# A change to a kernel

A Trainium2 kernel in raw Bass. Each change is traced through the code before it is run; then its result is given, and at the end why.

## The inputs

From the reference program:

~~~python
D_MODEL = 1024
BATCH = 1
SEQ = 1024
DEPTH = 1
HEAD_DIM = 64
Q_BLOCK = 128
CONV_WIDTH = 3
CONV_CH = 256
DSA_HEADS = 4
IDX_HEADS = 4
IDX_DIM = 64
DSA_TOPK_MAX = 256
FOX_HEADS = 4
SWA_HEADS = 4
SWA_KV_HEADS = 2
WINDOW = 128
N_BRANCH = 4
BRANCH_WIDTH = 256
D_FF = -(-8 * D_MODEL // (3 * 256)) * 256
RMS_EPS = 1e-6
N_MOD = 6
IN_SIZES = (
    CONV_CH, CONV_CH, CONV_CH,
    DSA_HEADS * HEAD_DIM, HEAD_DIM, HEAD_DIM,
    IDX_HEADS * IDX_DIM, IDX_DIM, IDX_HEADS,
    FOX_HEADS * HEAD_DIM, FOX_HEADS * HEAD_DIM, FOX_HEADS * HEAD_DIM, FOX_HEADS,
    SWA_HEADS * HEAD_DIM, SWA_KV_HEADS * HEAD_DIM, SWA_KV_HEADS * HEAD_DIM,
    N_BRANCH * D_MODEL,
)
IN_WIDTH = sum(IN_SIZES)
kernel_name = "hybrid_gated_parallel_mixers"
_drawn_inputs = setup_inputs
def setup_inputs(seed: int = 0) -> dict:
    key = jax.random.key(seed)
    ks = jax.random.split(key, 16)
    nrm = lambda k, shape, s: jax.random.normal(k, shape, jnp.float32) * s
    return {
        "x": nrm(ks[0], (BATCH, SEQ, D_MODEL), 1.0),
        "c": nrm(ks[1], (BATCH, D_MODEL), 1.0),
        "w_ada": nrm(ks[2], (DEPTH, D_MODEL, N_MOD * D_MODEL), 0.5 * D_MODEL ** -0.5),
        "b_ada": nrm(ks[3], (DEPTH, N_MOD * D_MODEL), 0.02),
        "norm_g": 1.0 + nrm(ks[4], (DEPTH, 4, D_MODEL), 0.05),
        "w_in": nrm(ks[5], (DEPTH, D_MODEL, IN_WIDTH), D_MODEL ** -0.5),
        "conv_w": nrm(ks[6], (DEPTH, CONV_WIDTH, CONV_CH), CONV_WIDTH ** -0.5),
        "fox_bias": 2.0 + nrm(ks[7], (DEPTH, FOX_HEADS), 0.5),
        "swa_sinks": nrm(ks[8], (DEPTH, SWA_HEADS), 0.5),
        "w_branch": nrm(ks[9], (DEPTH, N_BRANCH, BRANCH_WIDTH, D_MODEL), BRANCH_WIDTH ** -0.5),
        "w_o": nrm(ks[10], (DEPTH, D_MODEL, D_MODEL), D_MODEL ** -0.5),
        "w_gate": nrm(ks[11], (DEPTH, D_MODEL, D_FF), D_MODEL ** -0.5),
        "w_up": nrm(ks[12], (DEPTH, D_MODEL, D_FF), D_MODEL ** -0.5),
        "w_down": nrm(ks[13], (DEPTH, D_FF, D_MODEL), D_FF ** -0.5),
    }
def setup_inputs(seed=0):
    import zlib
    import numpy as np
    out = dict(_drawn_inputs(seed))
    spreads = {}
    factors = {'fox_bias': 2.905, 'swa_sinks': 8.0}
    for name, (base, spread) in spreads.items():
        noise = np.random.default_rng([zlib.crc32(name.encode()), seed]).standard_normal(out[name].shape)
        drawn = base * np.exp(spread * noise) if base else spread * noise
        out[name] = __import__('jax').numpy.asarray(drawn.astype(out[name].dtype))
    for name, factor in factors.items():
        out[name] = (out[name] * factor).astype(out[name].dtype)
    return out
~~~

## The kernel

This version passes the check below. Parts that the changes do not touch are left out, as marked.

~~~python
from contextlib import ExitStack, contextmanager
import concourse.bass as bass
from concourse import mybir
F32 = mybir.dt.float32
F32R = mybir.dt.float32r
BF16 = mybir.dt.bfloat16
ALU = mybir.AluOpType
ACT = mybir.ActivationFunctionType
P = 128
D = 1024
L = 1024
KT = D // P
TT = L // P
HALF = 512
HD = 64
HEADS = 4
BW = 256
BT = BW // P
FF = -(-8 * D // (3 * 256)) * 256
FT = FF // P
FG = FT // 2
TOPK = min(256, L // 4)
KB0 = TOPK // P
WINDOW = 128
EPS = 1e-6
BIG = 1e30
TAKEN = -3e38
VD, VF, VS, VWI, VFF = 0, 64, 320, 448, 452
VN = 456
T_IDX, T_CONV, T_FOX, T_SWA, T_AFS = 0, 3, 9, 13, 16
T_DSA = T_AFS + 3 * KT
T_GD = T_DSA + 3
T_WO = T_GD + KT
T_FFN = T_WO + KT
GT = (KT + BT) * P
FFN_AT = (0, 1, 3, 5)
FFN_AHEAD = ((1,), (2, 3), (4, 5), (6,))
U_FOX, U_SWA, U_DSA = 0, HEADS * TT, HEADS * TT + TT
O_FOX, O_SWA, O_DSA = 0, 2 * TT, 3 * TT
MIX0 = 1
class Order:
    def __init__(self, eng, sem):
        self.eng, self.sem, self.base, self.k = eng, sem, 0, 0
    def mark(self, ins):
        ins.then_inc(self.sem, 1)
        self.k += 1
    def wait(self):
        self.eng.wait_ge(self.sem, self.base + self.k)
    def then_wait(self, ins):
        self.mark(ins)
        self.wait()
    @contextmanager
    def loop(self, n, per):
        start = self.base + self.k
        with self.eng.Fori(0, n) as i:
            self.base, self.k = start + i * per, 0
            yield i
            assert self.k == per, (self.k, per)
        self.base, self.k = start + n * per, 0
def build(nc, x, w_z, w_v, w_gates, w_o, w_ffn, w_ada, cols, rows, per_head, consts, window_bias, distance, out):
    with ExitStack() as ctx:
        def sb(name, shape, dt=F32):
            return ctx.enter_context(nc.sbuf_tensor(name, shape, dt))
        def sem(name):
            return ctx.enter_context(nc.semaphore(name))
# ... lines 66 to 96 left out
        ps = ctx.enter_context(nc.psum_tensor("ps", [P, 8, HALF], F32))
        ya_dram = nc.dram_tensor("ya_dram", (P, BT, L), F32, kind="Internal").ap()
        mix_dram = nc.dram_tensor("mix_dram", (P, KT, L), F32, kind="Internal").ap()
# ... lines 100 to 112 left out
        sc_at, at = {}, TT * VN
# ... lines 114 to 129 left out
        def y_hi(buf):
            return y_t[:, buf, 0]
        def y_lo(buf):
            return y_t[:, buf, 1]
# ... lines 134 to 138 left out
        stacks = {T_IDX: ("q", (ys[0], ys[1]), region_c[:, 0:L]), T_IDX + 1: ("q", (ys[2], ys[3]), region_c[:, L:2 * L]),
                  T_IDX + 2: ("k", (ys[4],), ys[5]),
                  T_FOX: ("q", (stack_a[:, 0], stack_a[:, 1]), region_d[:, :]),
                  T_FOX + 1: ("q", (stack_a[:, 3], ys[0]), region_d[:, :]),
                  T_FOX + 2: ("kk", (ys[5], ys[7]), stack_a[:, 2]),
                  T_FOX + 3: ("kk", (ys[1], ys[2]), ys[3]),
# ... lines 145 to 149 left out
        def lo_halves(T):
            return 2 * sum(t < T for t in stack_order)
# ... lines 152 to 175 left out
        s_zf = sem("s_zf")
        s_z_lo = sem("s_z_lo")
        s_moved = {T: sem(f"s_moved{T}") for T in stacks if stacks[T][0] != "k"}
# ... lines 179 to 191 left out
        s_forget = sem("s_forget")
# ... lines 193 to 197 left out
        s_pt = sem("s_pt")
# ... lines 199 to 231 left out
        def group_of(u):
            kind, b, h = units[u]
            if kind == "fox":
                return O_FOX + h // 2 * TT + b, h % 2 == 0, h % 2 == 1
            if kind == "swa":
                return O_SWA + b, True, True
            return O_DSA + b, h == 0, h == HEADS - 1
        def group_bank(u):
            return ps[:, 2 + group_of(u)[0] % 2, :]
        def group_turned(u, y):
            kind, b, h = units[u]
            src = group_bank(u)[:, BW:2 * BW].rearrange("p (c n) -> p c n", c=BT)
            q = slice(b * P, (b + 1) * P)
            if kind == "fox":
                return y[:, h // 2, q], src[:, 0]
            return y[:, :, q], src
        def window_cols(ap, b):
            v = ap.rearrange("p (h n) -> p h n", h=HEADS)
            return v[:, :, P:2 * P] if b == 0 else v
        def logits_ps(u):
            return ps[:, 4 + 2 * (u % 2):6 + 2 * (u % 2), :].rearrange("p a n -> p (a n)")
        def z_dest(T, half):
            c = slice(half * HALF, (half + 1) * HALF)
            if T < T_FOX:
                return z[:, (0, 1, 2, 3, 0, 2)[T - T_CONV], c], 1.0
            if T < T_AFS:
                return z[:, T - T_SWA, c], HD ** -0.5 if T < T_SWA + 2 else 1.0
            return z[:, T - T_WO, c], 1.0
        def stack_scale(T):
            return HD ** -0.5 if stacks[T][0] == "q" and T >= T_FOX else 1.0
        def stack_parts(T):
            kind, hi, _ = stacks[T]
            return [(slice(0, P), hi[0])] if kind == "k" else list(zip(rows_of, hi))
        def score_units(n):
            every = [(b, h) for b in range(KB0, TT) for h in range(HEADS)]
            return [(i, *every[i]) for i in range(3 * n, min(3 * n + 3, len(every)))]
        def gate_tiles(T):
            return T_AFS <= T < T_DSA or T_GD <= T < T_WO
        def width(T):
            return GT if gate_tiles(T) else D
# ... lines 272 to 275 left out
        def _(sp):
# ... lines 277 to 279 left out
            def ada_load(n, chunk, k):
                if n >= 3:
                    sp.wait_ge(s_ada_used, n - 2)
                sp.dma_start(ada_raw[n % 3], w_ada[chunk, k]).then_inc(s_ada[n % 3], 16)
            def tile_load(T, src, i=0, step=0):
                if T >= 2:
                    sp.wait_ge(s_w_lo, T - 1 + i * step)
                sp.dma_start(raw[:, T % 2, 0:src.shape[-1]], src).then_inc(s_raw[T % 2], 16)
            def x_load(t):
                sp.dma_start(xs[:, t], x[t * P:(t + 1) * P, :]).then_inc(s_xt[t], 16)
# ... lines 290 to 293 left out
                    ada_load(chunk * KT + k, chunk, k)
                sp.dma_start(raw_v[:, vw_half[chunk]], w_v[:, vw_half[chunk]]).then_inc(s_rawv, 16)
            for t in range(2, TT):
                x_load(t)
            for T in range(T_AFS):
                tile_load(T, w_z[T])
                if T == T_FOX:
                    for ch in range(BT):
                        sp.wait_ge(s_conv, ch + 1)
                        sp.dma_start(ya_dram[:, ch, :], pt[ch]).then_inc(s_ya_out, 16)
            sp.wait_ge(s_moved[T_FOX + 1], 32)
            sp.dma_start(region_d[:, :], window_bias).then_inc(s_table, 16)
            sp.wait_ge(s_of, O_SWA)
            sp.wait_ge(s_ya_out, 16 * BT)
            for ch in range(BT):
                sp.dma_start(ya_back[:, ch], ya_dram[:, ch, :]).then_inc(s_ya_in, 16)
            with sp.Fori(0, 3 * KT // 2) as i:
                for j in range(2):
                    tile_load(T_AFS + j, w_gates[i * 2 + j], i, 2)
            tile_load(T_DSA, w_z[T_AFS])
            tile_load(T_DSA + 1, w_z[T_AFS + 1])
            for dt in range(KT):
                sp.wait_ge(s_mix, MIX0 + 2 * (2 * KT + dt + 1))
                sp.dma_start(mix_dram[:, dt, :], z[:, dt]).then_inc(s_spill, 16)
            sp.dma_start(region_d[:, :], distance).then_inc(s_table, 16)
            tile_load(T_DSA + 2, w_z[T_AFS + 2])
            for j in range(2):
                tile_load(T_GD + j, w_gates[3 * KT + j])
            sp.wait_ge(s_of, O_DSA + TT)
            sp.wait_ge(s_spill, 16 * KT)
            for dt in range(KT):
                sp.dma_start(z[:, dt], mix_dram[:, dt, :]).then_inc(s_refill, 16)
            for k in range(KT):
                for j in range(4):
                    ada_load(2 * KT + 4 * k + j, 2 + j, k)
                T = T_GD + 2 + k
# ... lines 330 to 349 left out
        def _(pe):
            def product(o, a_hi, a_lo, m_hi, m_lo, first, last):
                pe.matmul(o, a_hi, m_hi, start=first, stop=False)
                pe.matmul(o, a_hi, m_lo, start=False, stop=False)
                return pe.matmul(o, a_lo, m_hi, start=False, stop=last)
            def tile_half(o, slot, half, k0=0, n=KT, m_hi=h_hi, m_lo=h_lo):
                for k in range(n):
                    w = slice((k0 + k) * P, (k0 + k + 1) * P)
                    c = slice(half * HALF, (half + 1) * HALF)
                    mm = product(o, w_t[:, slot, 0, w], w_t[:, slot, 1, w], m_hi[:, k, c], m_lo[:, k, c],
                                 k == 0, k == n - 1)
                return mm
            def turn_x(t):
                pe.wait_ge(s_norm, t + 1)
                if t >= 2:
                    pe.wait_ge(s_hval, 2 * (t - 1))
                for k in range(KT):
                    mm = pe.transpose(ps[:, 2 * (t % 2) + k // 4, (k % 4) * P:(k % 4 + 1) * P],
                                      xs[:, t, k * P:(k + 1) * P], ident)
                mm.then_inc(s_ht, 1)
            def norm_x1(t):
                pe.wait_ge(s_norm, TT + t + 1)
                pe.wait_ge(s_hval, 2 * (TT + t - 1))
                for k in range(KT):
                    mm = pe.matmul(ps[:, 2 * (t % 2) + k // 4, (k % 4) * P:(k % 4 + 1) * P],
                                   x1[:, t, k * P:(k + 1) * P], diag[:, t % 2, :], start=True, stop=True)
                mm.then_inc(s_ht, 1)
# ... lines 377 to 385 left out
            def token_major(t):
                pe.wait_ge(s_h, 2 * (t + 1))
                if t >= 2:
                    pe.wait_ge(s_vn, t - 1)
                c = slice(t * P, (t + 1) * P)
                for k in range(KT):
                    if t == 0 and k == KT // 2:
                        pe.wait_ge(s_vw_lo, 2)
                    mm = product(ps[:, 4 + t % 2, 0:VN], h_hi[:, k, c], h_lo[:, k, c], vw_hi[:, k, :],
                                 vw_lo[:, k, :], k == 0, k == KT - 1)
                mm.then_inc(s_v, 1)
# ... lines 397 to 403 left out
            def z_half(T, half):
                e = 2 * T + half
                if half == 0:
                    pe.wait_ge(s_w_lo, T + 1)
                if e >= 2:
                    pe.wait_ge(s_zf, e - 1)
                if T - 1 in stacks:
                    pe.wait_ge(s_z_lo, lo_halves(T - 1) + half + 1)
                tile_half(ps[:, half, :], T % 2, half).then_inc(s_z, 1)
            def z_group(T0, n):
                for T in range(T0, T0 + n):
                    z_half(T, 0)
                    z_half(T, 1)
            def stack_product(o, Tq, Tk, head, q, k):
                i = head % 2
                _, keys, keys_lo = stacks[Tk]
                queries, hi_rows = stacks[Tq][1][i], rows_of[i]
                pe.matmul(o, queries[:, q], keys[i % len(keys)][:, k], start=True, stop=False)
                return pe.matmul(o, queries[hi_rows, q], keys_lo[hi_rows, k], start=False, stop=True)
            pe.wait_ge(s_hval, 2 * TT)
            z_group(T_IDX, T_CONV - T_IDX)
            for n in range(2 * (T_FOX - T_CONV)):
                z_half(T_CONV + n // 2, n % 2)
                for r, b, h in score_units(n):
                    if r == 0:
                        pe.wait_ge(s_z_lo, lo_halves(T_CONV))
                        pe.wait_ge(s_moved[T_IDX], 32)
                        pe.wait_ge(s_moved[T_IDX + 1], 32)
                        pe.wait_ge(s_vn, TT)
                    if r >= 2:
                        pe.wait_ge(s_relu, r - 1)
                    for c0 in range(0, (b + 1) * P, HALF):
                        c1 = min(c0 + HALF, (b + 1) * P)
                        mm = stack_product(logits_ps(r)[:, c0:c1], T_IDX + h // 2, T_IDX + 2, h,
                                           slice(b * P, (b + 1) * P), slice(c0, c1))
                    mm.then_inc(s_s, 1)
            r = HEADS * (TT - KB0)
            z_group(T_FOX, T_SWA - T_FOX)
            def forget_sums(h0):
                for j in range(2):
                    pe.wait_ge(s_fu, h0 + j + 1)
                    if h0 == 0:
                        pe.wait_ge(s_relu, r)
                    for c in range(2):
                        mm = pe.matmul(ps[:, 4 + 2 * j + c, :], minus, lg[j][:, c * HALF:(c + 1) * HALF],
                                       start=True, stop=True)
                    mm.then_inc(s_fp, 1)
            def logits(u):
                kind, b, h = units[u]
                if u >= 2:
# ... lines 454 to 476 left out
            def turn(u):
                kind, b, h = units[u]
                pe.wait_ge(s_exp, u + 1)
                if u >= 1:
                    pe.wait_ge(s_pt, u)
                blocks = [2 * hh + c for hh in range(HEADS) for c in ((0, 1) if b else (1,))] \
                    if kind == "swa" else range(b + 1)
                for c in blocks:
                    mm = pe.transpose(ps[:, c // 4, (c % 4) * P:(c % 4 + 1) * P],
                                      lg[u % 2][:, c * P:(c + 1) * P], ident)
                mm.then_inc(s_t, 1)
            def values(u):
                kind, b, h = units[u]
                g, first, last = group_of(u)
                pe.wait_ge(s_pt, u + 1)
                if first and g >= 2:
                    pe.wait_ge(s_of, g - 1)
                bank = group_bank(u)
                if kind == "swa":
                    cs = (0, 1) if b else (1,)
                    parts = [(hh, [(2 * hh + c, b - 1 + c, VS + hh // 2 * HD) for c in cs]) for hh in range(HEADS)]
                elif kind == "fox":
                    parts = [(h % 2, [(c, c, VF + h * HD) for c in range(b + 1)])]
                else:
                    parts = [(h, [(c, c, VD) for c in range(b + 1)])]
                for col, terms in parts:
                    for n, (c, block_, v0) in enumerate(terms):
                        mm = pe.matmul(bank[:, col * HD:(col + 1) * HD], pt[u % 2][:, c * P:(c + 1) * P],
                                       vn[:, block_, v0:v0 + HD], start=n == 0, stop=n == len(terms) - 1)
                mm.then_inc(s_pv, 1)
            def turn_out(u):
                g, _, last = group_of(u)
                if not last:
                    return
                pe.wait_ge(s_y_tok, g + 1)
                for c in range(1 if units[u][0] == "fox" else BT):
                    mm = pe.transpose(group_bank(u)[:, BW + c * P:BW + (c + 1) * P],
                                      y_tok[g % 2][:, c * P:(c + 1) * P], ident)
                mm.then_inc(s_turned, 1)
            def attention(u0, n):
                end = u0 + n
                logits(u0)
                logits(u0 + 1)
                for u in range(u0, end):
                    if u + 2 < end:
                        logits(u + 2)
                    turn(u)
                    if u - 2 >= u0:
                        turn_out(u - 2)
                    if u > u0:
                        values(u - 1)
                turn_out(end - 2)
                values(end - 1)
                turn_out(end - 1)
            forget_sums(0)
            pe.wait_ge(s_forget, 2)
            pe.wait_ge(s_z_lo, lo_halves(T_SWA))
            for T in (T_FOX, T_FOX + 2):
                pe.wait_ge(s_moved[T], 32)
            attention(U_FOX, 2 * TT)
            for T in (T_FOX + 1, T_FOX + 3):
                pe.wait_ge(s_moved[T], 32)
            forget_sums(2)
            pe.wait_ge(s_forget, 4)
            attention(U_FOX + 2 * TT, 2 * TT)
            pe.wait_ge(s_pt, U_SWA)
            z_group(T_SWA, T_AFS - T_SWA)
            pe.wait_ge(s_zf, 2 * T_AFS)
            attention(U_SWA, TT)
            pe.wait_ge(s_pt, U_DSA)
            pe.wait_ge(s_of, O_DSA)
            def gate_pairs(T0, buf):
                with pe.Fori(0, KT // 2) as i:
                    for j in range(2):
                        pe.wait_ge(s_w_lo, i * 2 + (T0 + j + 1))
                        for half in range(2):
                            pe.wait_ge(s_zf, i * 4 + (2 * (T0 + j) + half - 1))
                            slot = (T0 + j) % 2
                            tile_half(ps[:, half, :], slot, half)
                            tile_half(ps[:, 2 + half, :], slot, half, KT, BT, y_hi(buf), y_lo(buf)) \
                                .then_inc(s_z, 1)
# ... lines 558 to 562 left out
            z_group(T_DSA, T_GD - T_DSA)
            pe.wait_ge(s_z_lo, lo_halves(T_GD))
            for T in (T_DSA, T_DSA + 1):
                pe.wait_ge(s_moved[T], 32)
            attention(U_DSA, HEADS * TT)
            pe.wait_ge(s_pt, U_DSA + HEADS * TT)
            pe.wait_ge(s_of, O_DSA + TT)
            gate_pairs(T_GD, 1)
            pe.wait_ge(s_ada_used, 6 * KT)
            for j, chunk in ((0, 0), (1, 3)):
                for c in range(2):
                    mm = pe.matmul(ps[:, 4 + 2 * j + c, :], ones, ada_sum2[:, chunk, c * HALF:(c + 1) * HALF],
                                   start=True, stop=True)
            pe.wait_ge(s_zf, 2 * T_WO)
            for c in range(2):
                for k in range(KT):
# ... lines 579 to 582 left out
            z_group(T_WO, KT)
            pe.wait_ge(s_zf, 2 * T_FFN)
            pe.wait_ge(s_mod, 4)
            def turn_o(t):
                if t >= 1:
                    pe.wait_ge(s_x1, t)
                for k in range(KT):
                    mm = pe.transpose(ps[:, 4 + k // 4, (k % 4) * P:(k % 4 + 1) * P],
                                      z[:, k, t * P:(t + 1) * P], ident)
                mm.then_inc(s_ot, 1)
# ... lines 593 to 621 left out
        def _(act):
            order = Order(act, act_order)
            def split_hi(T, i=0, step=0, n=None):
                act.wait_ge(s_raw[T % 2], 16 * (T // 2 + 1) + i * (8 * step))
                if T >= 2:
                    act.wait_ge(s_z, 2 * (T - 1) + i * (2 * step))
                n = n or width(T)
                act.activation(w_t[:, T % 2, 0, 0:n], raw[:, T % 2, 0:n], ACT.Copy).then_inc(s_w_hi, 1)
            def z_half(T, half):
# ... lines 631 to 633 left out
                if T in stacks:
# ... lines 635 to 639 left out
                    for rows_, dst in stack_parts(T):
                        ins = act.activation(dst[rows_, c], ps[rows_, half, :], ACT.Copy, scale=stack_scale(T))
                    ins.then_inc(s_zf, 1)
                    return
                if T == T_CONV + 4 and half == 0:
# ... lines 645 to 647 left out
                dst, scale = z_dest(T, half)
                act.activation(dst, ps[:, half, :], ACT.Copy, scale=scale).then_inc(s_zf, 1)
            def z_group(T0, n):
                for T in range(T0, T0 + n):
                    z_half(T, 0)
                    z_half(T, 1)
            def h_hi_part(v):
                act.wait_ge(s_hval, v + 1)
                t, kh = (v // 2) % TT, v % 2
                act.activation(h_hi[:, 4 * kh:4 * kh + 4, t * P:(t + 1) * P],
                               h_tmp[:, kh * HALF:(kh + 1) * HALF].rearrange("p (k n) -> p k n", k=4),
                               ACT.Copy).then_inc(s_h_hi, 1)
            def square_sum(src, col, bank=6):
                order.then_wait(act.activation(ps[:, bank:bank + 2, :].rearrange("p a n -> p (a n)"), src, ACT.Square,
                                               accum_out=stat[:, col:col + 1]))
            def roots(c0, c1, s):
                act.activation(root[:, c0:c1], stat[:, c0:c1], ACT.Sqrt, scale=1.0 / D,
                               bias=eps[:, 0:1]).then_inc(s, 1)
# ... lines 666 to 668 left out
            def vw_hi_half(i):
                act.wait_ge(s_rawv, 16 * (i + 1))
                act.activation(vw_hi_flat[:, vw_half[i]], raw_v[:, vw_half[i]], ACT.Copy).then_inc(s_vw_hi, 1)
            def x_root(t):
                act.wait_ge(s_xt[t], 16)
                square_sum(xs[:, t], t)
                roots(t, t + 1, s_root)
            def v_out(t):
                act.wait_ge(s_v, t + 1)
                act.activation(vn[:, t, :], ps[:, 4 + t % 2, 0:VN], ACT.Copy).then_inc(s_vn, 1)
# ... lines 679 to 707 left out
            def group_hi(u):
                g, _, last = group_of(u)
                if not last or units[u][0] == "swa":
                    return
                act.wait_ge(s_turned, g + 1)
                dst, src = group_turned(u, y_hi(1))
                act.activation(dst, src, ACT.Copy).then_inc(s_o_hi, 1)
            def exponentials(u):
# ... lines 716 to 727 left out
                else:
                    w = lg[s][:, 0:(b + 1) * P]
                    col = h % 2 if kind == "fox" else h
                    act.activation(w, w, ACT.Exp, bias=neg[:, s, 0:1],
                                   accum_out=den[:, g % 4, col:col + 1]).then_inc(s_exp, 1)
            def attention(u0, n):
                end = u0 + n
                exponentials(u0)
                for u in range(u0, end):
                    kind, b, h = units[u]
                    if u + 1 < end:
                        exponentials(u + 1)
                    act.wait_ge(s_t, u + 1)
                    if u >= u0 + 2:
                        act.wait_ge(s_pv, u - 1)
                    bank = ps[:, 0:2, :].rearrange("p a n -> p (a n)")
                    if kind == "swa":
                        dst, src = window_cols(pt[u % 2], b), window_cols(bank, b)
                    else:
                        dst, src = pt[u % 2][:, 0:(b + 1) * P], bank[:, 0:(b + 1) * P]
                    act.activation(dst, src, ACT.Copy).then_inc(s_pt, 1)
                    if u >= u0 + 2:
                        group_hi(u - 2)
                group_hi(end - 2)
                group_hi(end - 1)
            act.wait_ge(s_ya_out, 16 * BT)
            attention(U_FOX, 2 * TT)
            attention(U_FOX + 2 * TT, 2 * TT)
            z_group(T_SWA, T_AFS - T_SWA)
            act.wait_ge(s_ya_in, 16 * BT)
            act.activation(y_hi(0), ya_back[:, :, :], ACT.Copy).then_inc(s_ya_hi, 1)
            attention(U_SWA, TT)
            def gate_pairs(T0, m0):
                with act.Fori(0, KT // 2) as i:
                    for j in range(2):
                        T = T0 + j
                        split_hi(T + 1, i, 2, GT)
                        for half in range(2):
                            act.wait_ge(s_z, i * 4 + (2 * T + half + 1))
                            act.wait_ge(s_mix, i * 4 + (MIX0 + m0 + 2 * j + half))
                            act.activation(sig, ps[:, half, :], ACT.Sigmoid)
                            act.activation(prj, ps[:, 2 + half, :], ACT.Copy).then_inc(s_zf, 1)
            gate_pairs(T_AFS, 0)
            act.activation(y_hi(0), y_s, ACT.Copy).then_inc(s_ys_hi, 1)
# ... lines 772 to 781 left out
            def o_root(t):
                act.wait_ge(s_ot, t + 1)
                square_sum(ps[:, 4:6, :].rearrange("p a n -> p (a n)"), TT + t)
                roots(TT + t, TT + t + 1, s_oroot)
# ... lines 786 to 796 left out
            def ffn_group(i, last):
                def split(m):
                    T = T_FFN + m
                    act.wait_ge(s_raw[T % 2], 16 * (T // 2 + 1) + i * 48)
                    if m in (2, 4):
                        dst = y_hi(1)[:, m // 2 - 1, :]
                    else:
                        j = {0: 0, 1: 1, 3: 2, 5: 3, 6: 4}[m]
                        act.wait_ge(s_z, i * 8 + (2 * (T_FFN + j) - 2))
                        dst = w_t[:, (T_FFN + j) % 2, 0, 0:D]
                    act.activation(dst, raw[:, T % 2, 0:D], ACT.Copy).then_inc(s_w_hi, 1)
# ... lines 808 to 831 left out
        def _(pool):
            order = Order(pool, pool_order)
            pool.memset(eps[:, :], EPS).then_inc(s_mix, 1)
            def split_lo(T, i=0, step=0, n=None):
                n = n or width(T)
                pool.wait_ge(s_w_hi, T + 1 + i * step)
                pool.tensor_tensor(w_t[:, T % 2, 1, 0:n], raw[:, T % 2, 0:n],
                                   w_t[:, T % 2, 0, 0:n].bitcast(F32), ALU.subtract).then_inc(s_w_lo, 1)
            def h_lo_part(v):
                pool.wait_ge(s_h_hi, v + 1)
                t, kh = (v // 2) % TT, v % 2
                at = (slice(None), slice(4 * kh, 4 * kh + 4), slice(t * P, (t + 1) * P))
                pool.tensor_tensor(h_lo[at], h_tmp[:, kh * HALF:(kh + 1) * HALF].rearrange("p (k n) -> p k n", k=4),
                                   h_hi[at].bitcast(F32), ALU.subtract).then_inc(s_h, 1)
            for i, part in enumerate(vw_half):
                pool.wait_ge(s_vw_hi, i + 1)
                pool.tensor_tensor(vw_lo_flat[:, part], raw_v[:, part], vw_hi_flat[:, part].bitcast(F32),
                                   ALU.subtract).then_inc(s_vw_lo, 1)
            for t in range(TT):
                h_lo_part(2 * t)
# ... lines 852 to 854 left out
            def stack_moves(T):
                kind, hi, lo = stacks[T]
                if kind == "q":
                    pool.wait_ge(s_z_lo, lo_halves(T) + 2)
                else:
                    pool.wait_ge(s_zf, 2 * T + 2)
                for i in range(2):
                    src = (lo if kind == "q" else hi[i])[rows_of[i]]
                    pool.dma_start(hi[i][rows_of[1 - i]], src).then_inc(s_moved[T], 16)
            for T in range(1, T_AFS + 1):
                split_lo(T)
                if T - 1 in s_moved:
                    stack_moves(T - 1)
            def gate_pairs(T0, first):
                with order.loop(KT // 2, 0 if first else 4) as i:
                    for j in range(2):
                        T = T0 + j
                        split_lo(T + 1, i, 2, GT)
                        for half in range(2):
                            c = slice(half * HALF, (half + 1) * HALF)
                            pool.wait_ge(s_zf, i * 4 + (2 * T + half + 1))
                            mix = z[:, i * 2 + j, c]
                            if first:
                                pool.tensor_tensor(mix, sig, prj, ALU.mult).then_inc(s_mix, 1)
                            else:
                                order.then_wait(pool.tensor_tensor(sig, sig, prj, ALU.mult))
                                pool.tensor_tensor(mix, mix, sig, ALU.add).then_inc(s_mix, 1)
# ... lines 882 to 903 left out
            def ffn_group(i, last):
                def split(m):
                    T = T_FFN + m
                    pool.wait_ge(s_w_hi, i * 6 + (T + 1))
                    if m in (2, 4):
                        hi, lo = y_hi(1)[:, m // 2 - 1, :], y_lo(1)[:, m // 2 - 1, :]
                    else:
                        slot = (T_FFN + {0: 0, 1: 1, 3: 2, 5: 3, 6: 4}[m]) % 2
                        hi, lo = w_t[:, slot, 0, 0:D], w_t[:, slot, 1, 0:D]
                    pool.tensor_tensor(lo, raw[:, T % 2, 0:D], hi.bitcast(F32), ALU.subtract).then_inc(s_w_lo, 1)
                for j in range(4):
                    for m in FFN_AHEAD[j]:
                        if m < 6 or not last:
                            split(m)
                    for half in range(2) if j in (1, 3) else ():
# ... lines 919 to 921 left out
                        pool.tensor_tensor(y_lo(0)[:, f, c], act2[half], y_hi(0)[:, f, c].bitcast(F32),
                                           ALU.subtract).then_inc(s_a_lo, 1)
            with pool.Fori(0, FG - 1) as i:
                ffn_group(i, False)
# ... lines 926 to 930 left out
        def _(dve):
# ... lines 932 to 935 left out
            def ada(n, k, dst):
                dve.wait_ge(s_ada[n % 3], 16 * (n // 3 + 1))
                src, s = ada_raw[n % 3], silu_c[:, k:k + 1]
                if k == 0:
                    ins = dve.tensor_scalar(dst, src, s, None, ALU.mult)
                else:
                    dve.wait_ge(s_ada_used, n - (0 if n < 2 * KT else 3))
                    ins = dve.scalar_tensor_tensor(dst, src, s, dst, ALU.mult, ALU.add)
                ins.then_inc(s_ada_used, 1)
            def normed_x(t):
                dve.wait_ge(s_root, t + 1)
                order.then_wait(dve.reciprocal(rstd[:, t:t + 1], root[:, t:t + 1]))
                dve.tensor_scalar(xs[:, t], xs[:, t], rstd[:, t:t + 1], None, ALU.mult).then_inc(s_norm, 1)
            dve.wait_ge(s_silu, 1)
            for k in range(KT):
# ... lines 951 to 955 left out
            def mod_columns(at, i, g):
                dve.tensor_tensor(mod_col[:, i, :], at[:, 0:KT], bias_col[i], ALU.add)
                order.then_wait(dve.tensor_tensor(mod_col[:, i + 1, :], at[:, KT:2 * KT], bias_col[i + 1], ALU.add))
                return dve.scalar_tensor_tensor(mod_col[:, i + 1, :], mod_col[:, i + 1, :], 1.0, g, ALU.add, ALU.mult)
# ... lines 960 to 962 left out
            def make_diag(t, col):
                if t >= 2:
                    dve.wait_ge(s_ht, TT + t - 1)
                dve.tensor_scalar(diag[:, t % 2, :], ident, rstd[:, col:col + 1], None, ALU.mult) \
                   .then_inc(s_norm, 1)
            def h_values(count, i):
                dve.wait_ge(s_ht, count + 1)
                for kh in range(2):
# ... lines 971 to 973 left out
                    for k in range(4):
                        kk = 4 * kh + k
                        ins = dve.tensor_scalar(h_tmp[:, kk * P:(kk + 1) * P],
                                                ps[:, 2 * (count % 2) + kh, k * P:(k + 1) * P],
                                                mod_col[:, i + 1, kk:kk + 1], mod_col[:, i, kk:kk + 1],
                                                ALU.mult, ALU.add)
                    ins.then_inc(s_hval, 1)
            for t in range(TT):
                h_values(t, 0)
                if t + 2 < TT:
                    normed_x(t + 2)
            dve.wait_ge(s_vn, TT)
            f3, fa, fe = (lf[:, i, :].rearrange("p (t h) -> p t h", t=TT) for i in (0, 1, 2))
            order.then_wait(dve.tensor_tensor(f3, vn[:, :, VFF:VFF + HEADS],
                                              fox_b.unsqueeze(1).broadcast_to((P, TT, HEADS)), ALU.add))
            dve.scalar_tensor_tensor(lf[:, 1, :], lf[:, 0, :], -1.0, lf[:, 0, :], ALU.mult, ALU.max) \
               .then_inc(s_fabs, 1)
            dve.wait_ge(s_fln, 1)
            order.then_wait(dve.scalar_tensor_tensor(lf[:, 2, :], lf[:, 0, :], 0.0, lf[:, 1, :], ALU.min,
                                                     ALU.subtract))
            def stack_lo(T):
                lo = stacks[T][2]
                for half in range(2):
                    c = slice(half * HALF, (half + 1) * HALF)
                    dve.wait_ge(s_zf, 2 * T + half + 1)
                    if T == T_FOX + 1 and half == 0:
                        dve.wait_ge(s_moved[T_FOX], 32)
                    for rows_, hi in stack_parts(T):
                        ins = dve.scalar_tensor_tensor(lo[rows_, c], ps[rows_, half, :], stack_scale(T),
                                                       hi[rows_, c].bitcast(F32), ALU.mult, ALU.subtract)
                    ins.then_inc(s_z_lo, 1)
            for T in range(T_IDX, T_CONV):
                stack_lo(T)
            r = 0
            for b in range(KB0, TT):
                n = (b + 1) * P
                for h in range(HEADS):
                    dve.wait_ge(s_relu, r + 1)
                    w = vn[:, b, VWI + h:VWI + h + 1]
                    if h == 0:
                        ins = dve.tensor_scalar(sc_at[b], lg[r % 2][:, 0:n], w, None, ALU.mult)
                    else:
                        dve.wait_ge(s_score, r)
                        ins = dve.scalar_tensor_tensor(sc_at[b], lg[r % 2][:, 0:n], w, sc_at[b], ALU.mult, ALU.add)
                    ins.then_inc(s_score, 1)
                    r += 1
                dve.wait_ge(s_score, r)
                order.mark(dve.tensor_tensor(sc_at[b][:, b * P:n], sc_at[b][:, b * P:n], tri, ALU.add))
            order.mark(dve.memset(conv_z[:, 0:2], 0.0))
            for c in range(BT):
                dve.wait_ge(s_zf, 2 * (T_CONV + 2 * c + 2))
                dve.tensor_tensor(conv_z[:, 2:L + 2], z[:, 2 * c], z[:, 2 * c + 1], ALU.mult).then_inc(s_prod, 1)
                dve.wait_ge(s_prod, c + 1)
                order.wait()
                order.then_wait(dve.tensor_scalar(pt[c], conv_z[:, 0:L], conv_w[:, c, 0:1], None, ALU.mult))
                for k in (1, 2):
                    order.then_wait(dve.scalar_tensor_tensor(pt[c], conv_z[:, k:L + k], conv_w[:, c, k:k + 1],
                                                             pt[c], ALU.mult, ALU.add))
            for c in range(BT):
                dve.wait_ge(s_zf, 2 * (T_CONV + 5 + c))
                dve.tensor_tensor(pt[c], pt[c], z[:, 2 * c], ALU.mult).then_inc(s_conv, 1)
            for T in range(T_FOX, T_SWA):
                stack_lo(T)
            def top_k(blocks):
                order.wait()
                with dve.Fori(0, TOPK // 8):
                    for n, b in enumerate(blocks):
                        dve.max(top8[:, n, :], sc_at[b])
                    dve.drain()
                    for n, b in enumerate(blocks):
                        dve.match_replace(sc_at[b], top8[:, n, :], sc_at[b], TAKEN)
                    dve.drain()
                for b in blocks:
                    order.mark(dve.tensor_scalar(sc_at[b], sc_at[b], TAKEN / 2, -BIG, ALU.is_gt, ALU.mult))
            def forget_sums(h0):
                for j in range(2):
                    spread = lg[j].rearrange("p (t n) -> p t n", t=TT)
                    dve.tensor_tensor(spread, upper.unsqueeze(1).broadcast_to((P, TT, P)),
                                      fe[:, :, h0 + j:h0 + j + 1].broadcast_to((P, TT, P)), ALU.mult) \
                       .then_inc(s_fu, 1)
                for j in range(2):
                    dve.wait_ge(s_fp, h0 + j + 1)
                    for b in range(TT):
                        src = ps[:, 4 + 2 * j + b // 4, (b % 4) * P:(b % 4 + 1) * P]
                        dst = forget[:, j, b * P:(b + 1) * P]
                        if b == 0:
                            ins = dve.tensor_copy(dst, src)
                        else:
                            ins = dve.tensor_scalar(dst, src, forget[:, j, b * P - 1:b * P], None, ALU.add)
                        if b < TT - 1:
                            order.then_wait(ins)
                    ins.then_inc(s_forget, 1)
                dve.wait_ge(s_forget, h0 + 2)
            def dsa_bias(u):
                _, b, h = units[u]
                n = (b + 1) * P
                slope = 2.0 ** -(HEADS + 1 + h)
                dist = region_d[:, L - n:L]
                if b < KB0:
                    order.mark(dve.tensor_scalar(spare[:, 0:n], dist, slope, None, ALU.mult))
                else:
                    order.mark(dve.scalar_tensor_tensor(spare[:, 0:n], dist, slope, sc_at[b], ALU.mult, ALU.add))
            def group_norm(u):
                kind, b, h = units[u]
                g, _, last = group_of(u)
                if not last:
                    return
                nh = 2 if kind == "fox" else HEADS
                dve.wait_ge(s_pv, u + 1)
                d, r = den[:, g % 4, 0:nh], rec[:, g % 2, 0:nh]
                if kind == "swa":
                    order.then_wait(dve.tensor_tensor(d, d, sink_e[:, u % 4, :], ALU.add))
                order.then_wait(dve.reciprocal(r, d))
                if g >= 2:
                    dve.wait_ge(s_turned, g - 1)
                dve.tensor_tensor(y_tok[g % 2][:, 0:nh * HD].rearrange("p (h d) -> p h d", h=nh),
                                  group_bank(u)[:, 0:nh * HD].rearrange("p (h d) -> p h d", h=nh),
                                  r.unsqueeze(2).broadcast_to((P, nh, HD)), ALU.mult).then_inc(s_y_tok, 1)
            def group_lo(u):
                kind, b, h = units[u]
                g, _, last = group_of(u)
                if not last:
                    return
                if kind == "swa":
                    dve.wait_ge(s_turned, g + 1)
                    dst, src = group_turned(u, y_s)
                    dve.tensor_copy(dst, src).then_inc(s_of, 1)
                else:
                    dve.wait_ge(s_o_hi, (g if kind == "fox" else g - TT) + 1)
                    dst, src = group_turned(u, y_lo(1))
                    hi, _ = group_turned(u, y_hi(1))
                    dve.tensor_tensor(dst, src, hi.bitcast(F32), ALU.subtract).then_inc(s_of, 1)
            def biased(u):
                kind, b, h = units[u]
# ... lines 1108 to 1112 left out
                if kind == "swa":
                    for hh in range(HEADS):
                        ins = dve.tensor_tensor_reduce(
                            window_cols(lg[s], b)[:, hh], window_cols(o, b)[:, hh],
                            window_cols(region_d[:, :], b)[:, hh], 1.0, TAKEN, ALU.add, ALU.max,
                            mx[:, s, hh:hh + 1])
                    ins.then_inc(s_lg, 1)
                    dve.wait_ge(s_lg, u + 1)
                    order.then_wait(dve.tensor_tensor(mx[:, s, :], mx[:, s, :], sinks, ALU.max))
                    order.then_wait(dve.tensor_scalar(neg[:, s, :], mx[:, s, :], -1.0, None, ALU.mult))
                    dve.tensor_tensor(sink_e[:, u % 4, :], sinks, neg[:, s, :], ALU.add).then_inc(s_neg, 1)
                    return
# ... lines 1125 to 1129 left out
                dve.wait_ge(s_lg, u + 1)
                dve.tensor_scalar(neg[:, s, 0:1], mx[:, s, 0:1], -1.0, None, ALU.mult).then_inc(s_neg, 1)
            def attention(u0, n):
                end = u0 + n
                dsa = units[u0][0] == "dsa"
                if dsa:
                    dsa_bias(u0)
                biased(u0)
                for u in range(u0, end):
                    if u + 1 < end:
                        if dsa:
                            dsa_bias(u + 1)
                        biased(u + 1)
                    if u >= u0 + 2:
                        group_norm(u - 2)
                    if u >= u0 + 3:
                        group_lo(u - 3)
                group_norm(end - 2)
                group_lo(end - 3)
                group_norm(end - 1)
                group_lo(end - 2)
                group_lo(end - 1)
            forget_sums(0)
            attention(U_FOX, 2 * TT)
            dve.wait_ge(s_t, 2 * TT)
            forget_sums(2)
            attention(U_FOX + 2 * TT, 2 * TT)
            dve.wait_ge(s_table, 16)
            attention(U_SWA, TT)
            top_k(range(KB0, TT))
            for T in range(T_DSA, T_GD):
                stack_lo(T)
            order.wait()
            dve.wait_ge(s_table, 32)
            attention(U_DSA, HEADS * TT)
            for k in range(KT):
                for j in range(4):
                    ada(2 * KT + 4 * k + j, k, ada_sum2[:, j])
            for dt in range(KT):
                dve.wait_ge(s_mix_hi, dt + 1)
                dve.tensor_tensor(h_lo[:, dt], z[:, dt], h_hi[:, dt].bitcast(F32), ALU.subtract).then_inc(s_mix_lo, 1)
            dve.wait_ge(s_rows, 64)
            dve.wait_ge(s_mod, 3)
# ... lines 1173 to 1180 left out
            for t in range(TT + 1):
                if t < TT:
                    dve.wait_ge(s_oroot, t + 1)
                    c = TT + t
                    order.then_wait(dve.reciprocal(rstd[:, c:c + 1], root[:, c:c + 1]))
                    order.then_wait(dve.scalar_tensor_tensor(o, o, rstd[:, c:c + 1], g_row[0], ALU.mult, ALU.mult))
                    dve.tensor_tensor(x1[:, t], o, x1[:, t], ALU.add).then_inc(s_x1, 1)
                if t >= 1:
# ... lines 1189 to 1195 left out
            def y_norm(t):
                dve.wait_ge(s_yroot, t + 1)
                order.then_wait(dve.reciprocal(rstd[:, t:t + 1], root[:, t:t + 1]))
                dve.scalar_tensor_tensor(z[:, t], z[:, t], rstd[:, t:t + 1], g_row[1], ALU.mult, ALU.mult) \
                   .then_inc(s_y_norm, 1)
            def ffn_group(i, last):
                for f in range(2):
                    for half in range(2):
                        n = 2 * f + half
                        dve.wait_ge(s_silu2, i * 4 + (n + 1))
                        dve.wait_ge(s_z, i * 8 + (2 * (T_FFN + 2 * f + 1) + half + 1))
                        dve.tensor_tensor(act2[half], ps[:, 2 + half, :], act2[half], ALU.mult).then_inc(s_a, 1)
                for q in range(2 * TT):
                    t, c = q // 2, q % 2
# ... lines 1210 to 1218 left out
def _host():
    import numpy as np
    i, j = np.arange(P)[:, None], np.arange(P)[None, :]
    f = np.float32
    consts = np.stack([(i == j).astype(f), np.where(j <= i, 0, -BIG).astype(f), (i <= j).astype(f),
                       np.ones((P, P), f), -np.ones((P, P), f)], 1)
    j = np.arange(2 * P)[None, :]
    dist = i - j + P
    window = np.stack([np.where((dist >= 0) & (dist < WINDOW), -(2.0 ** -(h + 1)) * dist, -BIG)
                       for h in range(HEADS)], 1).astype(f).reshape(P, HEADS * 2 * P)
    distance = -(i + (L - P) - np.arange(L)[None, :]).astype(f)
    return consts, window, distance
def kernel(x, c, w_ada, b_ada, norm_g, w_in, conv_w, fox_bias, swa_sinks, w_branch, w_o, w_gate, w_up, w_down):
# ... lines 1232 to 1242 left out
    def span(a, n=P):
        return list(range(a, a + n))
    def tile(w, columns):
        return w[:, columns].reshape(-1, P, len(columns)).transpose(1, 0, 2).reshape(P, -1)
# ... lines 1247 to 1260 left out
    w_gates = np.stack(gates)
# ... lines 1262 to 1269 left out
    def column(v):
        return v.reshape(KT, P).T
# ... lines 1272 to 1283 left out
    for name, a in feeds.items():
        a = np.ascontiguousarray(a)
        arrays[f"in_{name}"] = a
        args[name] = nc.dram_tensor(f"in_{name}", a.shape, mybir.dt.from_np(a.dtype), kind="ExternalInput").ap()
    args["out"] = nc.dram_tensor("out", (L, D), F32, kind="ExternalOutput").ap()
# ... lines 1289 to 1292 left out
~~~

## The check

Each version is built for the chip and then run in the instruction-level simulator with its race detector on. The run must end, and the outputs must be finite and agree with the reference within bounds. A version can fail by a data race, a semaphore race, a deadlock, NaN or inf, wrong values, a read of memory that it has not written, or a refusal by the build. The simulator fills memory that was never written with NaN and refuses most reads of bytes that still belong to an earlier tile.

## Change 1, to the kernel above

~~~diff
--- before.py
+++ after.py
@@ -438,7 +438,6 @@
                                            slice(b * P, (b + 1) * P), slice(c0, c1))
                     mm.then_inc(s_s, 1)
             r = HEADS * (TT - KB0)
-            z_group(T_FOX, T_SWA - T_FOX)
             def forget_sums(h0):
                 for j in range(2):
                     pe.wait_ge(s_fu, h0 + j + 1)
@@ -528,21 +527,23 @@
                 turn_out(end - 2)
                 values(end - 1)
                 turn_out(end - 1)
+            z_group(T_FOX, 2)
             forget_sums(0)
+            z_group(T_FOX + 2, 2)
             pe.wait_ge(s_forget, 2)
             pe.wait_ge(s_z_lo, lo_halves(T_SWA))
             for T in (T_FOX, T_FOX + 2):
                 pe.wait_ge(s_moved[T], 32)
             attention(U_FOX, 2 * TT)
+            pe.wait_ge(s_pt, 2 * TT)
+            z_group(T_SWA, 1)
+            forget_sums(2)
+            z_group(T_SWA + 1, 2)
+            pe.wait_ge(s_forget, 4)
+            pe.wait_ge(s_zf, 2 * T_AFS)
             for T in (T_FOX + 1, T_FOX + 3):
                 pe.wait_ge(s_moved[T], 32)
-            forget_sums(2)
-            pe.wait_ge(s_forget, 4)
-            attention(U_FOX + 2 * TT, 2 * TT)
-            pe.wait_ge(s_pt, U_SWA)
-            z_group(T_SWA, T_AFS - T_SWA)
-            pe.wait_ge(s_zf, 2 * T_AFS)
-            attention(U_SWA, TT)
+            attention(U_FOX + 2 * TT, 2 * TT + TT)
             pe.wait_ge(s_pt, U_DSA)
             pe.wait_ge(s_of, O_DSA)
             def gate_pairs(T0, buf):
@@ -752,11 +753,10 @@
                 group_hi(end - 1)
             act.wait_ge(s_ya_out, 16 * BT)
             attention(U_FOX, 2 * TT)
-            attention(U_FOX + 2 * TT, 2 * TT)
             z_group(T_SWA, T_AFS - T_SWA)
+            attention(U_FOX + 2 * TT, 2 * TT + TT)
             act.wait_ge(s_ya_in, 16 * BT)
             act.activation(y_hi(0), ya_back[:, :, :], ACT.Copy).then_inc(s_ya_hi, 1)
-            attention(U_SWA, TT)
             def gate_pairs(T0, m0):
                 with act.Fori(0, KT // 2) as i:
                     for j in range(2):
@@ -991,17 +991,19 @@
             dve.wait_ge(s_fln, 1)
             order.then_wait(dve.scalar_tensor_tensor(lf[:, 2, :], lf[:, 0, :], 0.0, lf[:, 1, :], ALU.min,
                                                      ALU.subtract))
+            def stack_lo_half(T, half):
+                lo = stacks[T][2]
+                c = slice(half * HALF, (half + 1) * HALF)
+                dve.wait_ge(s_zf, 2 * T + half + 1)
+                if T == T_FOX + 1 and half == 0:
+                    dve.wait_ge(s_moved[T_FOX], 32)
+                for rows_, hi in stack_parts(T):
+                    ins = dve.scalar_tensor_tensor(lo[rows_, c], ps[rows_, half, :], stack_scale(T),
+                                                   hi[rows_, c].bitcast(F32), ALU.mult, ALU.subtract)
+                ins.then_inc(s_z_lo, 1)
             def stack_lo(T):
-                lo = stacks[T][2]
                 for half in range(2):
-                    c = slice(half * HALF, (half + 1) * HALF)
-                    dve.wait_ge(s_zf, 2 * T + half + 1)
-                    if T == T_FOX + 1 and half == 0:
-                        dve.wait_ge(s_moved[T_FOX], 32)
-                    for rows_, hi in stack_parts(T):
-                        ins = dve.scalar_tensor_tensor(lo[rows_, c], ps[rows_, half, :], stack_scale(T),
-                                                       hi[rows_, c].bitcast(F32), ALU.mult, ALU.subtract)
-                    ins.then_inc(s_z_lo, 1)
+                    stack_lo_half(T, half)
             for T in range(T_IDX, T_CONV):
                 stack_lo(T)
             r = 0
@@ -1032,25 +1034,26 @@
             for c in range(BT):
                 dve.wait_ge(s_zf, 2 * (T_CONV + 5 + c))
                 dve.tensor_tensor(pt[c], pt[c], z[:, 2 * c], ALU.mult).then_inc(s_conv, 1)
-            for T in range(T_FOX, T_SWA):
-                stack_lo(T)
-            def top_k(blocks):
+            def top_k(blocks, rounds):
                 order.wait()
-                with dve.Fori(0, TOPK // 8):
+                for b in blocks:
+                    taken[b] += rounds
+                with dve.Fori(0, rounds):
                     for n, b in enumerate(blocks):
                         dve.max(top8[:, n, :], sc_at[b])
                     dve.drain()
                     for n, b in enumerate(blocks):
                         dve.match_replace(sc_at[b], top8[:, n, :], sc_at[b], TAKEN)
                     dve.drain()
-                for b in blocks:
-                    order.mark(dve.tensor_scalar(sc_at[b], sc_at[b], TAKEN / 2, -BIG, ALU.is_gt, ALU.mult))
-            def forget_sums(h0):
+            taken = dict.fromkeys(range(KB0, TT), 0)
+            rounds = TOPK // 8
+            def forget_spread(h0):
                 for j in range(2):
                     spread = lg[j].rearrange("p (t n) -> p t n", t=TT)
                     dve.tensor_tensor(spread, upper.unsqueeze(1).broadcast_to((P, TT, P)),
                                       fe[:, :, h0 + j:h0 + j + 1].broadcast_to((P, TT, P)), ALU.mult) \
                        .then_inc(s_fu, 1)
+            def forget_sums(h0):
                 for j in range(2):
                     dve.wait_ge(s_fp, h0 + j + 1)
                     for b in range(TT):
@@ -1149,14 +1152,27 @@
                 group_norm(end - 1)
                 group_lo(end - 2)
                 group_lo(end - 1)
-            forget_sums(0)
+            forget_spread(0)
+            for T in range(T_FOX, T_SWA):
+                for half in range(2):
+                    stack_lo_half(T, half)
+                    if T != T_FOX + 1:
+                        top_k([KB0], rounds // 8)
+                if T == T_FOX + 1:
+                    forget_sums(0)
             attention(U_FOX, 2 * TT)
             dve.wait_ge(s_t, 2 * TT)
+            forget_spread(2)
             forget_sums(2)
-            attention(U_FOX + 2 * TT, 2 * TT)
+            top_k([KB0], rounds - taken[KB0])
+            top_k([KB0 + 1], rounds // 4)
             dve.wait_ge(s_table, 16)
-            attention(U_SWA, TT)
-            top_k(range(KB0, TT))
+            attention(U_FOX + 2 * TT, 2 * TT + TT)
+            top_k(range(KB0 + 1, TT), rounds - taken[KB0 + 1])
+            top_k(range(KB0 + 2, TT), rounds - taken[TT - 1])
+            assert all(n == rounds for n in taken.values())
+            for b in range(KB0, TT):
+                order.mark(dve.tensor_scalar(sc_at[b], sc_at[b], TAKEN / 2, -BIG, ALU.is_gt, ALU.mult))
             for T in range(T_DSA, T_GD):
                 stack_lo(T)
             order.wait()
~~~

### Trace

1. Inventory, in diff order.
   - PE hunk 1: `z_group(T_FOX, T_SWA - T_FOX)` (tiles 9..12, banks 0-1) leaves its old place.
   - PE hunk 2: tiles 9, 10, then `forget_sums(0)` (banks 4-7), then tiles 11, 12. After units 0..15, tile 13, `forget_sums(2)`, tiles 14, 15, then one `attention` over units 16..39.
   - ACT: `z_group(T_SWA, 3)` moves ahead of units 16..31. The `ya_back` copy into `y_hi(0)` moves behind units 32..39.
   - DVE: `stack_lo` is split into halves. `top_k` takes a round count. `forget_sums` is split into spread and sums. Top-k rounds are spread out over `top8` and `sc_at`. The final thresholding is separate.
   - The SP and Pool streams are untouched.

2. Top-k counts. `rounds = 256 // 8 = 32`.
   - Block 2: tiles 9, 11 and 12, two halves each, `rounds // 8 = 4` per half, giving 6*4 = 24. Then `32 - 24 = 8`, total 32.
   - Block 3: 8, then `32 - 8 = 24` along with blocks 4..7, total 32.
   - Blocks 4..7: 24, then `rounds - taken[7] = 8`, total 32.
   The assert holds. Each round is max, drain, match_replace, drain, so a later call or the thresholding finds `sc_at[b]` drained. The thresholding marks `order`, and the `order.wait()` before the DSA attention covers it. Numerically the result is unchanged.

3. Does the earlier forget work hang or race? DVE runs `forget_spread(0)` before any fox stack wait, so `s_fu` reaches 2. PE needs `s_fu` 1 and 2 plus `s_relu` 24. All 24 relus were already consumed by DVE, and PE reaches this point after tiles 9 and 10. PE tile 10 needs the `s_z_lo` increments of tile 9, supplied by `stack_lo_half(9, ..)`. `stack_lo_half(10, 0)` waits `s_moved[T_FOX]` 32. Pool supplies that after `split_lo(10)`, once `s_z_lo` shows both halves of tile 9. DVE then waits `s_fp` 1 and 2, supplied before PE starts tile 11. This chain advances. `lg` is written only after its score readers on DVE, and the next `lg` writer, `biased`, comes after the `s_fp` waits.

4. Second forget block. `dve.wait_ge(s_t, 2 * TT)` still protects `lg` from the transposes. PE now does tile 13 first. Banks 0-1 are free because `pe.wait_ge(s_pt, 2 * TT)` requires ACT to have copied unit 15. ACT goes from unit 15 to `z_half(13, ..)`, so both engines agree. PE `forget_sums(2)` then waits `s_fu` 3 and 4, and DVE reaches these after its unit-15 work. Banks 4-7 are free at that point, since the `biased` reads precede the spreads on DVE. That part moves forward too.

5. Combined attention. Groups 8..15 and 16..23 are consecutive, `group_bank` alternates by `g % 2`, and `s_of`, `s_turned` and `s_y_tok` count through the join. `group_hi` skips swa, and `group_lo` uses `g + 1` on `s_turned` for swa. The counts continue with no gap. `s_table` 16 depends on `s_moved[T_FOX + 1]`, which is met early. Whether `ya_back` shares bytes with `y_s`, now that its reader comes last, depends on left-out allocation lines and is not guessed.

6. Weight-tile stream for tiles 13, 14, 15 and the next tile, 16. SP prints `for T in range(T_AFS): tile_load(T, w_z[T])`, which covers tiles 0..15. It continues with `sp.wait_ge(s_of, O_SWA)` (16), and only then the Fori with `tile_load(T_AFS + j, ...)`. Tile 16 is therefore loaded only after fox groups 0..15 have all finished. Groups 8..15 are units 16..31.

7. Where does ACT split tile 16? `gate_pairs(T_AFS, 0)` starts with `split_hi(T + 1, i, 2, GT)`, which is tile 17. Pool has `for T in range(1, T_AFS + 1): split_lo(T)`, so it expects `s_w_hi` 17 from a split of tile 16 before the gate loop. No printed ACT line between `z_group(T_SWA, ..)` and `gate_pairs` calls it.
   It cannot lie before the first fox attention. `split_hi(16)` waits `s_z` at 2*(16-1) = 30, meaning tile 14 is done. In the passing kernel PE did tile 14 only after all of fox, so ACT would have hung there.
   It therefore sits inside `z_half` (three unseen lines at its start), as a split one tile ahead, or else in the unseen head of `exponentials`, which is a poor fit. The default `width(T)` yielding `GT` for gate tiles, and `gate_pairs` splitting one ahead, both suit a split of `T + 1` in `z_half`. The exact line is left out. This placement is inferred from printed calls.

8. Does that split hang now? ACT order becomes: units 0..15, then `z_group(13..15)`, then units 16..39. During tile 15, `split_hi(16)` waits `s_raw[0]` at 16*(8+1) = 144. Even tiles 0..14 give 8 loads, or 128. The ninth is tile 16, held by SP at `s_of` 16. After units 0..15, `s_of` is 8. Groups 8..15 need `exponentials` and the `pt` copies of units 16..31 on ACT, which is behind the split. In-order queues give ACT no way to pass it.

9. The other engines in that state. PE is at tile 15 or at `pe.wait_ge(s_zf, 2 * T_AFS)` (32), and `s_zf` has not got past about 30. It issues no logits for unit 16. DVE finishes `forget_sums(2)` and the two `top_k` calls, then waits for unit 16 logits. Pool waits in `split_lo(16)` for `s_w_hi` 17. SP waits for `s_of` 16. The cycle is ACT -> SP load of tile 16 -> `s_of` 16 -> DVE `group_lo` -> ACT attention of units 16..31. In the old order ACT ran those units before `z_group(T_SWA, ..)`, so `s_of` reached 16 by itself and the load went out.

10. Weighing. The top-k arithmetic and the forget sums hold up. The `ya_back` and `forget` aliases cannot be seen, and the `ya_back` question would arise only past this stall. The tile-16 cycle does not depend on timing, and SP received no change to release the load earlier. Its only unseen link is the place of `split_hi(16)`, which the printed calls pin down closely. The forecast is a deadlock, with ACT waiting for the raw tile 16.

Verdict before the run: it deadlocks (chance of passing: 6 in 100).

### Result

The version deadlocked.

~~~text
DeadlockException: Deadlock detected!
simulate(): machine quiescent with 7 timeline(s) still parked — deadlock:
  Core 0: ACT waits for SP, SP waits for DVE, DVE waits for PE, PE waits for ACT.
  The program has branches, so an instruction said to be still to come may never run.
  Core 0: ACT is stuck at I-5117 (EventSemaphore, just before kernel.py:630): s_raw0 (Sem115) is 128 and must be >= 144. SP I-150 (DMACopy, kernel.py:287) would add 16, but comes 7 instructions after I-133, where SP is stuck; 13 more instructions would add to it.
  Core 0: SP is stuck at I-133 (EventSemaphore, just before kernel.py:309): s_of (Sem168) is 8 and must be >= 16. DVE I-7235 (TensorTensor, kernel.py:1108) would add 1, but comes 27 instructions after I-7200, where DVE is stuck; 23 more instructions would add to it.
  Core 0: DVE is stuck at I-7200 (EventSemaphore, just before kernel.py:1131): s_logit (Sem158) is 16 and must be >= 17. PE I-1950 (Matmult, kernel.py:473) would add 1, but comes 4 instructions after I-1946, where PE is stuck; 55 more instructions would add to it.
  Core 0: PE is stuck at I-1946 (EventSemaphore, just before kernel.py:421): s_zf (Sem134) is 30 and must be >= 32. ACT I-5120 (Activation, kernel.py:650) would add 1, but comes 2 instructions after I-5117, where ACT is stuck; 39 more instructions would add to it.
  Core 0: PL is stuck at I-6122 (TensorTensor, kernel.py:838): s_w_hi (Sem118) is 16 and must be >= 17. ACT I-5118 (Activation, kernel.py:630) would add 1, but comes 1 instruction after I-5117, where ACT is stuck; 30 more instructions would add to it.
~~~

## Trying a fix

Step 8 found it: ACT needs s_raw0 at 144, tile 16's load, while SP holds that load behind s_of 16 and DVE has reached 8. Loading tile 16 before that wait opens the cycle; the loop then starts at the second pair of gate tiles.

~~~diff
--- before.py
+++ after.py
@@ -304,11 +304,13 @@
             sp.wait_ge(s_moved[T_FOX + 1], 32)
             sp.dma_start(region_d[:, :], window_bias).then_inc(s_table, 16)
+            tile_load(T_AFS, w_gates[0])
             sp.wait_ge(s_of, O_SWA)
             sp.wait_ge(s_ya_out, 16 * BT)
             for ch in range(BT):
                 sp.dma_start(ya_back[:, ch], ya_dram[:, ch, :]).then_inc(s_ya_in, 16)
-            with sp.Fori(0, 3 * KT // 2) as i:
+            tile_load(T_AFS + 1, w_gates[1])
+            with sp.Fori(0, 3 * KT // 2 - 1) as i:
                 for j in range(2):
-                    tile_load(T_AFS + j, w_gates[i * 2 + j], i, 2)
+                    tile_load(T_AFS + 2 + j, w_gates[i * 2 + (j + 2)], i, 2)
             tile_load(T_DSA, w_z[T_AFS])
             tile_load(T_DSA + 1, w_z[T_AFS + 1])
~~~

Tile 16 now waits only for s_w_lo 15, which earlier splits supply. Two peeled loads and 11 pairs give 24 gate tiles, with the same slots and thresholds. The ya_back loads keep their wait. Columns 1024 to 1279 of raw and w_t are filled while fox units 16 to 31 still have to run; an unseen alias there, or one touching ya_back, is the main remaining risk. Chance of passing: 77 in 100.

The patched version passed the check.

The run confirms that loading tile 16 ahead of the `s_of` wait opens the cycle and that the unseen aliases harm nothing in the simulator; it was not run on a chip. It cures the fault and keeps the whole change. The forecast's "waits only for s_w_lo 15" is too narrow: the load also follows `sp.wait_ge(s_moved[T_FOX + 1], 32)` in SP's queue. Holding tile 15 back on PE and ACT would give up part of the change.

## Why change 1 failed

A queue that runs in order must not wait for data whose load is held behind a count that only its own later work can raise. The rule comes from the code; the Trainium skill's page on debugging hangs lists unsatisfiable semaphore waits as a cause, so a chip would hang too (not run). Before the change, ACT ran units 16..31 ahead of tiles 13..15, so the load's gate could open first.

The trace in hindsight. The forecast of a deadlock was right, and steps 6, 8 and 9 decided it.

Step 7 rested on left-out lines: it inferred that the split of tile 16 sits in `z_half`. The message fits that, with ACT stuck on the split before tile 15's first half. Step 9 left PE's place open; it is at the wait before the combined attention. The doubt in step 5 about `ya_back` and `y_s` is settled for the simulator only: the patched version keeps the late copy and passes.

To carry over. When an engine's in-order work is moved ahead of other work, list each look-ahead split or load it carries, and check that the queue feeding it is not gated on a count that only the overtaken work can raise.
